# A change to a kernel

A Trainium2 kernel in Tile for eight cores. Each change is traced through the code before it is run; then its result is given, and at the end why.

## The inputs

From the reference program:

~~~python
D_MODEL = 1024
BATCH = 1
SEQ = 256
DEPTH = 2
HEAD_DIM = 64
ROPE_THETA = 10000.0
NORM_EPS = 1e-6
A_HEADS = 8
IDX_HEADS = 4
IDX_DIM = 64
IDX_TOPK_MAX = 256
B_HEADS = 8
B_KV_HEADS = 2
WINDOW = 128
C_HEADS = 8
MOBA_BLOCK = 256
MOBA_TOPK = 3
C_Q_CHUNK = 64
Q_BLOCK = 128
N_BRANCH = 3
BRANCH_WIDTH = 8 * HEAD_DIM
D_FF = 4 * D_MODEL
IN_SIZES = (
    A_HEADS * HEAD_DIM, HEAD_DIM, HEAD_DIM,
    IDX_HEADS * IDX_DIM, IDX_DIM, IDX_HEADS,
    B_HEADS * HEAD_DIM, B_KV_HEADS * HEAD_DIM, B_KV_HEADS * HEAD_DIM,
    C_HEADS * HEAD_DIM, C_HEADS * HEAD_DIM, C_HEADS * HEAD_DIM,
    N_BRANCH * D_MODEL,
)
N_IN = sum(IN_SIZES)
kernel_name = 'hybrid_dsa_swa_moba_gated_block'
_drawn_inputs = setup_float32
def setup_float32(seed: int = 0) -> dict:
    key = jax.random.key(0)
    ks = jax.random.split(key, 10)
    f32 = jnp.float32
    x = jax.random.normal(ks[0], (BATCH, SEQ, D_MODEL), f32)
    norm1 = 1.0 + 0.01 * jax.random.normal(ks[1], (DEPTH, D_MODEL), f32)
    w_in = jax.random.normal(ks[2], (DEPTH, D_MODEL, N_IN), f32) * D_MODEL ** -0.5
    sinks = 0.5 * jax.random.normal(ks[3], (DEPTH, B_HEADS), f32)
    w_branch = jax.random.normal(ks[4], (DEPTH, N_BRANCH, BRANCH_WIDTH, D_MODEL), f32) * BRANCH_WIDTH ** -0.5
    w_out = jax.random.normal(ks[5], (DEPTH, D_MODEL, D_MODEL), f32) * D_MODEL ** -0.5
    norm2 = 1.0 + 0.01 * jax.random.normal(ks[6], (DEPTH, D_MODEL), f32)
    w_ff1 = jax.random.normal(ks[7], (DEPTH, D_MODEL, D_FF), f32) * D_MODEL ** -0.5
    w_ff2 = jax.random.normal(ks[8], (DEPTH, D_FF, D_MODEL), f32) * D_FF ** -0.5
    norm_f = 1.0 + 0.01 * jax.random.normal(ks[9], (D_MODEL,), f32)
    return {'x': x, 'norm1': norm1, 'w_in': w_in, 'sinks': sinks, 'w_branch': w_branch,
            'w_out': w_out, 'norm2': norm2, 'w_ff1': w_ff1, 'w_ff2': w_ff2, 'norm_f': norm_f}
def setup_float32(seed=0):
    import zlib
    import numpy as np
    out = dict(_drawn_inputs(seed))
    spreads = {}
    factors = {'norm1': 3.817, 'sinks': 6.477, 'norm2': 4.346, 'norm_f': 5.637}
    for name, (base, spread) in spreads.items():
        noise = np.random.default_rng([zlib.crc32(name.encode()), seed]).standard_normal(out[name].shape)
        drawn = base * np.exp(spread * noise) if base else spread * noise
        out[name] = __import__('jax').numpy.asarray(drawn.astype(out[name].dtype))
    for name, factor in factors.items():
        out[name] = (out[name] * factor).astype(out[name].dtype)
    return out
def setup_inputs():
    return {k: jnp.asarray(v).astype(jnp.bfloat16) for k, v in setup_float32(0).items()}
~~~

## The kernel

This version passes the check below. Parts that the changes do not touch are left out, as marked.

~~~python
import numpy as np
import ml_dtypes
import concourse.bass as bass
from concourse import mybir
from concourse.expressions import smin
L = 2
EPS = 1e-6
BIG = 1e30
AF = mybir.ActivationFunctionType
OP = mybir.AluOpType
AX = mybir.AxisListType
BF = mybir.dt.bfloat16
F32 = mybir.dt.float32
# ... lines 14 to 20 stand in the diff
    return {
        "sinks": (None, a),
        "w_branch": (None, None, None, a),
        "w_out": (None, None, a),
        "norm2": (None, a),
        "w_ff1": (None, None, a),
# ... lines 27 to 29 left out
def _constants():
    i = np.arange(128)
    ident = np.eye(128, dtype=np.float32)
# ... lines 33 to 37 left out
    swap_t = swap.T.copy()
    zeros = np.zeros((128, 128), np.float32)
    ishift, sshift = zeros.copy(), zeros.copy()
    ishift[64:, :64] = np.eye(64)
    sshift[64:, :64] = swap_t[64:, 64:]
    tri = np.where(i[None, :] <= i[:, None], 0.0, -BIG).astype(np.float32)
    win = np.where(i[None, :] > i[:, None], 0.0, -BIG).astype(np.float32)
    ch = np.concatenate([ident, swap_t, ident / 8, swap_t / 8, ishift / 8, sshift / 8], axis=1)
    cb = np.concatenate([zeros, tri, win, tri], axis=1)
# ... lines 47 to 53 stand in the diff
        self.make, self.psum, self.tile = make, psum, None
        self.writers, self.readers = [], []
        self.users_left = 0
    def __getitem__(self, key):
        if self.tile is None:
            self.tile = self.make()
        return self.tile[key]
# ... lines 61 to 70 stand in the diff
        o = Op()
        o.impl, o.idx, o.bias, o.dma, o.gated = impl, len(self.ops), self.bias, dma, gated
        preds = {p.idx: p for p in after}
        for t in r:
            preds.update((p.idx, p) for p in t.writers)
        for t in w:
            preds.update((p.idx, p) for p in t.readers)
        o.preds, o.succs = list(preds.values()), []
        for p in o.preds:
            p.succs.append(o)
        o.tiles = list(dict.fromkeys([*r, *w]))
        for t in r:
            t.readers.append(o)
        for t in w:
            t.writers.append(o)
        for t in o.tiles:
            t.users_left += 1
        self.ops.append(o)
        return o
    def _delay(self, src_engine, o, dst_engine):
        if o.dma:
            return 0
        return self.SAME[src_engine] if src_engine == dst_engine else self.LAT[src_engine]
    def order(self):
        for o in reversed(self.ops):
            dur = min(d for _, d in o.impl.values())
# ... lines 97 to 106 stand in the diff
        avail = [o for o in self.ops if o.npred == 0]
        bank_free = [0.0] * self.banks
        out = []
        while avail:
            best = None
            for o in avail:
                need = sum(1 for t in o.tiles if t.psum and t not in live)
                if need > len(bank_free):
                    continue
# ... lines 116 to 118 left out
                for e, (_, dur) in o.impl.items():
                    t = max([free[e], b] + [done[p][1] + self._delay(done[p][0], p, e) for p in o.preds])
                    key = (t, -o.prio) if len(o.impl) == 1 else (t + 0.3 * dur, -o.prio)
                    if best is None or key < best[0]:
                        best = (key, o, e, t, dur)
            assert best is not None, "out of PSUM banks"
            _, o, e, t, dur = best
            avail.remove(o)
            for x in o.tiles:
                if x.psum and x not in live:
                    live.add(x)
                    bank_free.remove(min(bank_free))
            end = t + dur
# ... lines 132 to 138 stand in the diff
                if x.psum and x.users_left == 0:
                    bank_free.append(end + 200)
            for x in o.succs:
                x.npred -= 1
                if x.npred == 0:
                    avail.append(x)
            out.append((t, end, o, e))
        assert len(out) == len(self.ops)
        out.sort(key=lambda z: z[0])
        return out
def kernel(tc, ins, outs):
# ... lines 150 to 153 left out
    ch_d = nc.inline_tensor(ch_np, name="const_hf")
    cf_d = nc.inline_tensor(cf_np, name="const_f32")
    V, S, T, G = nc.vector, nc.scalar, nc.tensor, nc.gpsimd
    with (
        tc.sbuf_pool(name="keep", bufs=1) as kp,
        tc.sbuf_pool(name="work", bufs=2) as wk,
        tc.psum_pool(name="psum", bufs=8) as pp,
    ):
        def ps(dt=F32):
            return pp.tile([128, 512 if dt == F32 else 1024], dt, name="ps", tag="ps")
        xt = kp.tile([128, 2, 1024], BF, name="xt")
# ... lines 165 to 172 stand in the diff
        onesf = kp.tile([128, 128], F32, name="onesf")
        mhalf = kp.tile([128, 1], F32, name="mhalf")
        warm = kp.tile([128, 256], BF, name="warm")
        V.memset(warm[:], 1.0)
        G.affine_select(idt[:], warm[:, 0:128], pattern=[[-1, 128]], base=0, channel_multiplier=1, compare_op=OP.is_equal, fill=0.0)
        G.memset(mhalf[:], -0.5)
        V.memset(onesf[:], 1.0)
        nsk = kp.tile([128, 2], F32, name="nsk")
        skf = kp.tile([128, 2], F32, name="skf")
# ... lines 182 to 194 stand in the diff
        def token(nm):
            if nm not in tok:
                tok[nm] = LazyTile()
            return tok[nm]
        def load(nm, fn, dma, gated=True):
            return prog.op({"SP": (fn, 380)}, [], [token(nm)], dma=dma, gated=gated)
        def dma(dst, src):
            return lambda: nc.sync.dma_start(out=dst(), in_=src())
# ... lines 203 to 212 stand in the diff
        load("gq", dma(lambda: gq[0:1, :], lambda: ins["norm1"][1:2, bass.ds(pid * 128, 128)]), 3)
        load("gq", dma(lambda: gq[1:3, :], lambda: ins["norm2"][:, :]), 3)
        load("gq", dma(lambda: gq[3:4, :], lambda: ins["norm_f"].rearrange("(o p) -> o p", o=1)), 3)
        W = []
        def weights(l):
            w = kp.tile([128, 8, NW], BF, name=f"w{l}")
            wg = kp.tile([128, 8, 384], BF, name=f"wg{l}")
            wba = LazyTile(lambda: kp.tile([64, 8, 128], BF, name=f"wba{l}", tag="wba"))
            wbb = kp.tile([128, 8, 128], BF, name=f"wbb{l}")
            wo = LazyTile(lambda: kp.tile([128, 8, 128], BF, name=f"wo{l}", tag="wo"))
            f1 = LazyTile(lambda: kp.tile([128, 8, 512], BF, name=f"f1{l}", tag="f1"))
            f2 = LazyTile(lambda: kp.tile([128, 4, 1024], BF, name=f"f2{l}", tag="f2"))
            W.append((w, wg, wba, wbb, wo, f1, f2))
        for l in range(L):
            weights(l)
        def loads(l):
            w, wg, wba, wbb, wo, f1, f2 = W[l]
            wi = ins["w_in"][l].rearrange("(k p) c -> p k c", p=128)
            wb = ins["w_branch"]
            def ld(nm, dst, n, off):
                load((l, nm), dma(lambda: w[:, :, dst:dst + n], lambda: wi[:, :, off()]), n * 11.4 if n > 4 else 100)
            def at(off, n=64):
# ... lines 235 to 241 stand in the diff
            ld("pb0", 324, 64, at(lambda: pid * 64))
            ld("pb0", 388, 64, at(lambda: pid * 64 + 964))
            ld("pb1", 452, 64, at(lambda: pid * 64 + 1732))
            ld("pb1", 516, 64, at(lambda: pid * 64 + 2244))
            ld("pb2", 580, 64, lambda: slice(512, 576))
            ld("pb2", 644, 64, at(lambda: (pid >> 2) * 64 + 1476))
            for n in range(3):
                for h in range(2):
                    load((l, "g", n), dma(lambda n=n, h=h: wg[:, :, n * 128 + h * 64:n * 128 + h * 64 + 64],
# ... lines 251 to 263 left out
        recv, pay = {}, {}
        for l in range(L):
            for c in range(2):
# ... lines 267 to 271 left out
                for nm, np_, f, dt in specs:
                    recv[l, c, nm] = LazyTile(lambda t=kp.tile([np_, 8, f], dt, name=f"rv_{nm}{l}{c}"): t)
                    if nm == "f":
                        pay[l, c, nm] = LazyTile(lambda c=c: kp.tile([128, 8, 128], BF, name="pf", tag=f"xin{c}"))
                    else:
                        pay[l, c, nm] = LazyTile(lambda t=kp.tile([np_, f], dt, name=f"py_{nm}{l}{c}"): t)
        def work(shape, dt, name, c):
            return LazyTile(lambda: wk.tile(shape, dt, name=name, tag=f"{name}{c}", bufs=1))
        def keep(shape, dt, name):
            return LazyTile(lambda: kp.tile(shape, dt, name=name))
        def psum(dt=F32):
            return LazyTile(lambda: ps(dt), psum=True)
        def pe(fn, cols, r, w, after=()):
            return prog.op({"PE": (fn, cols * 0.54)}, r, w, after)
        def dve(fn, n, r, w, after=()):
            return prog.op({"DVE": (fn, n * 1.042 + 68)}, r, w, after)
        def act(fn, n, r, w, after=()):
            return prog.op({"ACT": (fn, n * 0.833 + 70)}, r, w, after)
        def pool(fn, dur, r, w):
            return prog.op({"POOL": (fn, dur)}, r, w)
        def copy(dst, src, n, r, w, fast=1):
            return prog.op({"DVE": (lambda: V.tensor_copy(dst(), src()), n * 1.042 / fast + 68),
                            "ACT": (lambda: S.copy(dst(), src()), n * 0.833 + 70)}, r, w)
        def scaled(dst, src, col, n, r, w, fast=1):
            return prog.op({"DVE": (lambda: V.tensor_scalar(dst(), src(), col(), None, OP.mult), n * 1.042 / fast + 68),
                            "ACT": (lambda: S.activation(dst(), src(), AF.Copy, scale=col()), n * 0.833 + 70)}, r, w)
        keys = list(recv)
        with tc.collective(replica_groups=GROUPS, shared_outs=[recv[k][:] for k in keys], sems=len(keys)) as cc:
            sem = dict(zip(keys, cc.sems))
            def exch(l, c, nm):
                dst, src = recv[l, c, nm], pay[l, c, nm]
                kw = dict(rearrange="R p S f -> S p R f") if nm == "f" else dict(repeat="R p f -> S p R f")
                def fn():
                    inc = cc.remote_dma_broadcast_einops(dst[:], src[:], remote_sem=sem[l, c, nm], **kw)
                    cc.wait_inc(sem[l, c, nm], inc, acquire=[dst[:]])
                prog.op({"POOL": (fn, 60)}, [src], [dst], dma=11 if nm in ("s1", "s2") else 364 if nm == "a" else 728)
            def mm(out, lhsT, rhs, start, stop):
                T.matmul(out, lhsT=lhsT, rhs=rhs, start=start, stop=stop, skip_group_check=True)
            g = keep([128, 8], F32, "g")
            gps = psum(BF)
# ... lines 312 to 336 stand in the diff
                dve(lambda: V.tensor_scalar(ss[:], ss[:], 1.0 / (1024 * 256), EPS / 256, OP.mult, OP.add), 1, [ss], [ss])
                tp2 = psum(BF)
# ... lines 339 to 350 stand in the diff
                pool(lambda: G.tensor_tensor(rc[:], ss[:], mhalf[:], OP.pow), 550, [ss], [rc])
# ... lines 352 to 358 stand in the diff
            def layer(c, l, xh, xl, th, tl, ss, xres):
                prog.bias = BIAS * (1 - c)
                nk = c + 1
                K = 128 * nk
                tk = ctok[c]
                w, wg, wba, wbb, wo, f1, f2 = W[l]
                hi = lambda k: xh[:, k, 0:128]
                lo = (lambda k: xl[:, k, 128:256]) if l == 0 else (lambda k: xl[:, k, :])
                if l > 0:
                    ss = mean(l - 1, c, "s2")
                rc = rsqrt(ss, c)
                pa = psum()
                last = []
                for e in range(2):
                    for h in range(2):
# ... lines 374 to 388 stand in the diff
                ih, il = pay[l, c, "ih"], pay[l, c, "il"]
                iq = work([128, 128], F32, "iq", c)
                dve(lambda: V.tensor_tensor(ih[:], pr[:, 0:128], rb[:], OP.mult), 128, [pr, rb], [ih])
                exch(l, c, "ih")
                dve(lambda: V.tensor_tensor(iq[:], pr[:, 0:128], rb[:], OP.mult), 128, [pr, rb], [iq])
                dve(lambda: V.tensor_tensor(il[:], iq[:], ih[:], OP.subtract), 128, [iq, ih], [il])
# ... lines 395 to 414 stand in the diff
                scaled(lambda: vv[:], lambda: pv[:, 4:196], lambda: rc[:], 192, [pv, rc], [vv])
                pb = psum()
                for t, off in enumerate((324, 452, 580)):
                    def fn(t=t, off=off):
                        for k in range(8):
                            mm(pb[:, t * 128:(t + 1) * 128], w[:, k, off:off + 128], hi(k), k == 0, k == 7)
                    pe(fn, 1024, [*th, xh, token((l, f"pb{t}"))], [pb])
                pbv = lambda: pb[:, 0:384].rearrange("p (t n) -> p t n", t=3)
                xc = work([128, 3, 128], HF, "xc", c)
# ... lines 424 to 443 left out
                pse = [psum(), psum()]
                def fs(part):
                    def fn():
                        for hh in range(2):
                            for j in range(nk):
                                for b in range(2):
                                    rows = slice(64 * b, 64 * b + 64)
                                    sq, sk_ = (hh, 4) if b == 0 else (5 - hh, 0)
                                    o_ = pse[b][:, hh * 256 + j * 128:hh * 256 + j * 128 + 128]
                                    if part == 0:
                                        mm(o_, recv[l, c, "ih"][rows, sq, :], kh[j][rows, sk_, :], hh == 0 and j == 0, False)
                                    else:
                                        mm(o_, recv[l, c, "ih"][rows, sq, :], kl[j][rows, sk_, :], False, False)
                                        mm(o_, recv[l, c, "il"][rows, sq, :], kh[j][rows, sk_, :], False, True)
                    return fn
                o1 = pe(fs(0), 3 * K, [recv[l, c, "ih"], *kh], pse)
                pe(fs(1), 5 * K, [recv[l, c, "ih"], recv[l, c, "il"], *kh, *kl], pse, [o1])
                rl = LazyTile(lambda: wk.tile([128, 4, K], F32, name="rl", tag=f"rl{c}", bufs=1))
# ... lines 462 to 473 stand in the diff
                def attend(b, p, masks, mdeps, after, extra):
                    def fn():
                        for i, m in enumerate(masks):
                            mm(p[:, 0:K], identb, m(), False, i == len(masks) - 1)
                    pe(fn, K * len(masks) + 120, [*mdeps], [p], after)
                    neg = work([128, 1], F32, f"ng{b}", c)
                    dve(lambda: V.reduce_max(neg[:], p[:, 0:K], axis=AX.X, negate=True), K, [p], [neg])
                    if extra:
                        dve(lambda: V.tensor_tensor(neg[:], neg[:], nsk[:, l:l + 1], OP.min), 1, [neg, nskt], [neg])
                    P = work([128, K], HF, f"P{b}", c)
                    rs = work([128, 1], F32, f"rs{b}", c)
                    act(lambda: S.activation(P[:], p[:, 0:K], AF.Exp, bias=neg[:], accum_out=rs[:]), K + 110, [p, neg], [P, rs])
                    if extra:
                        es = work([128, 1], F32, "es", c)
# ... lines 488 to 501 stand in the diff
                        for j in range(nk):
                            mm(po[olo:olo + 64, 0:128], kv[j][:, vo:vo + 64], PT[:, j * 128:(j + 1) * 128], j == 0, j == nk - 1)
                    pe(fn, K + 150, [PT, *kv], [po])
                pB, pC, pA = psum(), psum(), psum()
                o1 = pe(lambda: qk(pB, 64, 0, 2, True), 128 * nk, [r2, *k2], [pB])
                PTB = attend("b", pB, [lambda: mtri if c == 0 else mb1], [token("cb")], [o1], True)
                o1 = pe(lambda: qk(pC, 0, 1, 3, True), 128 * nk, [r2, *k2], [pC])
                PTC = attend("c", pC, [lambda: mtri if c == 0 else mc1], [token("cb")], [o1], False)
                po = psum()
                pvmm(po, 64, 64, PTB)
                pvmm(po, 0, 128, PTC)
                copy(lambda: pay[l, c, "bc"][:], lambda: po[:, 0:128], 128, [po], [pay[l, c, "bc"]])
                exch(l, c, "bc")
                pg = psum()
                for n in range(3):
                    def fn(n=n):
# ... lines 518 to 525 stand in the diff
                    dve(lambda: V.max(m8[:], sc[:]), K, [sc], [m8])
                    o2 = dve(lambda: V.match_replace(sc[:], m8[:], sc[:], -3e38), K, [sc, m8], [sc])
                    if it == 6:
                        gate_a = o2
                am = work([128, K], BF, "am", c)
                dve(lambda: V.tensor_scalar(am[:], sc[:], -2e38, -BIG, OP.is_gt, OP.mult), K // 2, [sc], [am])
                masks = ([lambda: mtri] if c == 0 else []) + [lambda: am[:]]
                o1 = pe(lambda: qk(pA, 0, 0, 2, True), 128 * nk, [r2, *k2], [pA], [gate_a])
                PTA = attend("a", pA, masks, [am, token("cb")], [o1], False)
                poa = psum()
                pvmm(poa, 0, 0, PTA)
                copy(lambda: pay[l, c, "a"][:], lambda: poa[0:64, 0:128], 128, [poa], [pay[l, c, "a"]])
                exch(l, c, "a")
                rbc, rva = recv[l, c, "bc"], recv[l, c, "a"]
                uB, uC, uA = psum(), psum(), psum()
                def fu():
                    for r in range(8):
# ... lines 543 to 560 stand in the diff
                xg1 = work([128, 128], F32, "xg1", c)
                scaled(lambda: xg1[:], lambda: xres[:], gcol(1 + l), 128, [xres, gs], [xg1])
                pw = psum()
                rm = recv[l, c, "m"]
                def fw():
                    for k in range(8):
# ... lines 567 to 573 stand in the diff
                def send_sq(xv, nms):
                    sq = work([128, 128], F32, "sq", c)
                    act(lambda: S.activation(sq[:], xv[:], AF.Square), 128, [xv], [sq])
                    pq = psum()
                    pe(lambda: T.matmul(pq[:, 0:1], lhsT=sq[:], rhs=onesf[:, 0:1], start=True, stop=True), 240, [sq], [pq])
                    copy(lambda: pay[l, c, nms][:], lambda: pq[:, 0:1], 1, [pq], [pay[l, c, nms]])
# ... lines 580 to 586 left out
                for t in range(4):
                    def fn(t=t):
                        for k in range(8):
                            mm(ph[t // 2][:, (t % 2) * 128:(t % 2) * 128 + 128], f1[:, k, t * 128:(t + 1) * 128], rx[:, k, :], k == 0, k == 7)
# ... lines 591 to 604 left out
                for kk in range(2):
                    for half in range(2):
                        def fn(half=half, kk=kk):
                            for d in range(4):
                                dd = half * 4 + d
                                for k in range(2):
                                    mm(pz[half][:, d * 128:(d + 1) * 128], f2[:, 2 * kk + k, dd * 128:(dd + 1) * 128], hid[kk][:, k, :],
                                       kk == 0 and d == 0 and k == 0, kk == 1 and k == 1)
# ... lines 613 to 651 left out
            def back(c):
                prog.bias = BIAS * (1 - c)
                xf = recv[L - 1, c, "x2"]
                rc = rsqrt(mean(L - 1, c, "s2"), c)
                pt = psum(HF)
                def fn():
                    for k in range(8):
                        T.transpose(pt[:, k * 128:(k + 1) * 128], xf[:, k, :], identh)
                pe(fn, 1024, [xf], [pt])
                of = LazyTile(lambda: wk.tile([128, 1024], BF, name="of", tag=f"rl{c}", bufs=1))
# ... lines 662 to 670 stand in the diff
            dve(lambda: V.tensor_scalar(gs[:, 0:4], gps2[:, 0:4], 1.0 / 16, None, OP.mult), 4, [gps2], [gs])
            dve(lambda: V.tensor_scalar(gs[:, 5:7], gps2[:, 1:3], 1.0 / 32, None, OP.mult), 2, [gps2], [gs])
            nskt = LazyTile()
            dve(lambda: V.tensor_copy(skf[:], sk[:]), 2, [token("sk")], [nskt])
            dve(lambda: V.tensor_scalar(nsk[:], sk[:], -1.0, None, OP.mult), 2, [token("sk")], [nskt])
            for l in range(L):
                if l:
                    prog.bias = 0.0
# ... lines 679 to 702 left out
~~~

## The check

Each version is built for the chip and then run in the instruction-level simulator with its race detector on. The run must end, and the outputs must be finite and agree with the reference within bounds. A version can fail by a data race, a semaphore race, a deadlock, NaN or inf, wrong values, a read of memory that it has not written, or a refusal by the build. The simulator fills memory that was never written with NaN and refuses most reads of bytes that still belong to an earlier tile. Tile gives a tile its slot at its first write; tiles of one tag take their slots in the order in which the code first writes them, while other ready work may be reordered; a deadlock over slots is found when the kernel is built.

## Change 1, to the kernel above

~~~diff
--- before.py
+++ after.py
@@ -14,7 +14,7 @@
 HF = mybir.dt.float16
 GROUPS = [list(range(8))]
 NW = 708
-GATE_FROM = 5000.0
+GATE_FROM = 7000.0
 BIAS = 7000.0
 def input_shard_spec():
     a = ("core_a", "core_b", "hbm")
@@ -47,7 +47,9 @@
     inv = 1.0 / (10000.0 ** (np.arange(0, 64, 2, dtype=np.float32) / 64.0))
     ang = (np.arange(256, dtype=np.float32)[None, :] * inv.astype(np.float32)[:, None]).astype(np.float32)
     cos, sin = np.cos(ang), np.sin(ang)
-    cf = np.concatenate([np.tile(cos, (4, 1)), np.tile(sin, (4, 1)), swap_t, ident], axis=1)
+    cos, sin = np.tile(cos, (4, 1)), np.tile(sin, (4, 1))
+    cf = np.concatenate([cos[:, :128], sin[:, :128], swap_t, cos[:, 128:], sin[:, 128:]], axis=1)
+    ch = np.concatenate([ch, cos, sin], axis=1)
     return cb.astype(ml_dtypes.bfloat16), ch.astype(np.float16), cf.astype(np.float32)
 class LazyTile:
     def __init__(self, make=None, psum=False):
@@ -61,10 +63,10 @@
 class Op:
     __slots__ = ("impl", "preds", "succs", "tiles", "idx", "prio", "npred", "bias", "dma", "gated")
 class Program:
-    LAT = {"PE": 230, "DVE": 170, "ACT": 210, "POOL": 170, "SP": 0}
-    SAME = {"PE": 0, "DVE": 120, "ACT": 130, "POOL": 60, "SP": 0}
-    DMA_LEAD = {"POOL": 450, "SP": 650, "ACT": 650}
-    DMA_DONE = {"POOL": 400, "SP": 900, "ACT": 900}
+    LAT = {"PE": 198, "DVE": 145, "ACT": 170, "POOL": 80, "SP": 0}
+    SAME = {"PE": 0, "DVE": 127, "ACT": 140, "POOL": 60, "SP": 0}
+    DMA_LEAD = {"POOL": 270, "SP": 650, "ACT": 650}
+    DMA_DONE = {"POOL": 330, "SP": 900, "ACT": 900}
     def __init__(self, banks):
         self.ops, self.banks, self.bias = [], banks, 0.0
     def op(self, impl, r=(), w=(), after=(), dma=0.0, gated=False):
@@ -97,10 +99,8 @@
             e = next(iter(o.impl))
             if o.dma:
                 dur += self.DMA_LEAD[e] + o.dma + self.DMA_DONE[e]
-            o.prio = dur + max((self._delay(e, o, next(iter(x.impl))) + x.prio for x in o.succs), default=0)
+            o.prio = dur + max((self._delay(e, o, next(iter(x.impl))) + x.prio for x in o.succs), default=o.bias)
             o.npred = len(o.preds)
-        for o in self.ops:
-            o.prio += o.bias
         free = {e: 0.0 for e in self.LAT}
         dma_free = 0.0
         done, live = {}, set()
@@ -132,7 +132,7 @@
             free[e] = end
             if o.dma:
                 dma_free = max(dma_free, end + self.DMA_LEAD[e]) + o.dma
-                end = dma_free + self.DMA_DONE[e]
+                end = dma_free + self.DMA_DONE[e] + (600.0 if o.gated and t > 14000 else 0.0)
             done[o] = (e, end)
             for x in o.tiles:
                 x.users_left -= 1
@@ -165,8 +165,9 @@
         xo = kp.tile([128, 2, 128], BF, name="xo")
         idt = kp.tile([128, 128], BF, name="idt")
         cb = kp.tile([128, 512], BF, name="cb")
-        ch = kp.tile([128, 768], HF, name="ch")
-        cf = kp.tile([128, 768], F32, name="cf")
+        ch = kp.tile([128, 1280], HF, name="ch")
+        cf = kp.tile([128, 640], F32, name="cf")
+        identf = kp.tile([128, 128], F32, name="identf")
         gr = kp.tile([8, 128], BF, name="gr")
         gq = kp.tile([4, 128], BF, name="gq")
         sk = kp.tile([128, 2], BF, name="sk")
@@ -182,13 +183,14 @@
         xin = ins["x"][0].rearrange("(c p) d -> p c d", p=128)
         nc.sync.dma_start(out=xt[:, 0], in_=xin[:, 0])
         nc.scalar.dma_start(out=gr[:], in_=ins["norm1"][0].rearrange("(k p) -> k p", p=128))
-        nc.scalar.dma_start(out=cf[:], in_=cf_d[:, :])
+        nc.scalar.dma_start(out=cf[:, 0:384], in_=cf_d[:, 0:384])
         pid = nc.sync.partition_id()
         identb, identh, swp = idt[:], ch[:, 0:128], ch[:, 128:256]
         ident8, swp8, ishift8, sshift8 = (ch[:, 256 + 128 * i:384 + 128 * i] for i in range(4))
         mtri, mc1, mb1 = cb[:, 128:256], cb[:, 0:256], cb[:, 256:512]
-        cosT, sinT = cf[:, 0:256], cf[:, 256:512]
-        swpf, identf = cf[:, 512:640], cf[:, 640:768]
+        cosf, sinf = (cf[:, 0:128], cf[:, 384:512]), (cf[:, 128:256], cf[:, 512:640])
+        cosh, sinh = ch[:, 768:1024], ch[:, 1024:1280]
+        swpf = cf[:, 256:384]
         ctok = [slice(0, 128), slice(128, 256)]
         prog = Program(7)
         tok = {}
@@ -203,10 +205,12 @@
         prog.op({"SP": (lambda: None, 380)}, [], [token("x0")], dma=780)
         prog.op({"ACT": (lambda: None, 700)}, [], [token("gr")], dma=11)
         prog.op({"POOL": (lambda: None, 1400)}, [], [token("id")])
-        prog.op({"ACT": (lambda: None, 700)}, [], [token("cf")], dma=1160)
+        prog.op({"ACT": (lambda: None, 700)}, [], [token("cf0")], dma=580)
+        prog.op({"POOL": (lambda: G.tensor_copy(identf[:], idt[:]), 400)}, [token("id")], [token("idf")])
         prog.op({"SP": (lambda: None, 950)}, [], [])
         load("x1", dma(lambda: xt[:, 1], lambda: xin[:, 1]), 780)
-        load("ch", dma(lambda: ch[:], lambda: ch_d[:, :]), 600)
+        load("cf1", dma(lambda: cf[:, 384:640], lambda: cf_d[:, 384:640]), 390)
+        load("ch", dma(lambda: ch[:], lambda: ch_d[:, :]), 980)
         load("cb", dma(lambda: cb[:], lambda: cb_d[:, :]), 400)
         load("sk", dma(lambda: sk[:], lambda: ins["sinks"].rearrange("l o -> o l").broadcast_to([128, 2])), 56)
         load("xo", dma(lambda: xo[:], lambda: ins["x"][0, :, bass.ds(pid * 128, 128)].rearrange("(c p) d -> p c d", p=128)), 364)
@@ -235,7 +239,7 @@
                 return lambda: bass.ds(off(), n)
             ld("idx", 0, 64, at(lambda: smin(pid * 64 + 640, 896)))
             ld("idx", 64, 64, at(lambda: smin(1088 - pid * 64, 896)))
-            ld("v", 128, 4, lambda: slice(960, 964))
+            ld("iw", 128, 4, lambda: slice(960, 964))
             ld("v", 132, 64, lambda: slice(576, 640))
             ld("v", 196, 64, at(lambda: (pid >> 2) * 64 + 1604))
             ld("v", 260, 64, at(lambda: pid * 64 + 2756))
@@ -312,25 +316,45 @@
             pe(lambda: T.transpose(gps[:, 0:8], gr[:], identb[0:8, 0:8]), 128, [token("gr"), token("id")], [gps])
             dve(lambda: V.tensor_scalar(g[:], gps[:, 0:8], 1.0 / 16, None, OP.mult), 8, [gps], [g])
             kst = {}
+            spare = W[1][0][:].rearrange("p k n -> p (k n)")
+            prod = lambda: spare[:, 0:2048].bitcast(F32).rearrange("p (k n) -> p k n", k=8)
+            whi = lambda: spare[:, 2048:3072].bitcast(HF).rearrange("p (k n) -> p k n", k=8)
+            wlo = lambda: spare[:, 3072:4096].rearrange("p (k n) -> p k n", k=8)
+            w1t = [token((1, n)) for n in ("idx", "iw", "v", "pb0", "pb1", "pb2")]
+            iwt = keep([128, 8, 4], F32, "iwt")
+            iwh = keep([128, 8, 4], HF, "iwh")
+            iwl = keep([128, 8, 4], BF, "iwl")
+            wht, wlt = [LazyTile(), LazyTile()], [LazyTile(), LazyTile()]
+            def fold():
+                w0 = W[0][0]
+                gb = lambda e, n, m: g[:, e:e + n].unsqueeze(2).to_broadcast([128, n, m])
+                for i, e in enumerate((0, 4)):
+                    pt_ = LazyTile()
+                    dve(lambda e=e: V.tensor_tensor(prod()[:, e:e + 4], w0[:, e:e + 4, 0:128], gb(e, 4, 128), OP.mult),
+                        512, [token((0, "idx")), g, *w1t], [pt_])
+                    act(lambda e=e: S.copy(whi()[:, e:e + 4], prod()[:, e:e + 4]), 512, [pt_, *w1t], [wht[i]])
+                    prog.op({en: (lambda e=e, q=q: q.tensor_tensor(wlo()[:, e:e + 4], prod()[:, e:e + 4], whi()[:, e:e + 4], OP.subtract), d)
+                             for en, q, d in (("DVE", V, 600), ("POOL", G, 1230))}, [pt_, wht[i], *w1t], [wlt[i]])
+                dve(lambda: V.tensor_tensor(iwt[:], w0[:, :, 128:132], gb(0, 8, 4), OP.mult), 32, [token((0, "iw")), g], [iwt])
+                dve(lambda: V.tensor_copy(iwh[:], iwt[:]), 32, [iwt], [iwh])
+                dve(lambda: V.tensor_tensor(iwl[:], iwt[:], iwh[:], OP.subtract), 32, [iwt, iwh], [iwl])
             def front(c):
                 prog.bias = BIAS * (1 - c)
                 tx = token(f"x{c}")
                 tp = psum(BF)
-                xhl = LazyTile(lambda: kp.tile([128, 8, 256], HF, name=f"xin{c}", tag=f"xin{c}"))
-                xg = LazyTile(lambda: wk.tile([128, 8, 128], F32, name="xg", tag=f"rl{c}", bufs=1))
+                xh_t = LazyTile(lambda: kp.tile([128, 8, 128], HF, name=f"xin{c}", tag=f"xin{c}"))
+                xb_t = LazyTile(lambda: wk.tile([128, 8, 128], BF, name="xb", tag=f"rl{c}", bufs=1))
                 def tr():
                     for k in range(8):
                         T.transpose(tp[:, k * 128:(k + 1) * 128], xt[:, c, k * 128:(k + 1) * 128], identb)
                 pe(tr, 1024, [tx, token("id")], [tp])
                 tpv = lambda e: tp[:].rearrange("p (k t) -> p k t", k=8)[:, e:e + 4]
-                xh, xl = [LazyTile(), LazyTile()], [LazyTile(), LazyTile()]
-                xgt = [LazyTile(), LazyTile()]
+                xh, xb = [LazyTile(), LazyTile()], [LazyTile(), LazyTile()]
                 for i, e in enumerate((0, 4)):
-                    dve(lambda e=e: V.tensor_tensor(xg[:, e:e + 4], tpv(e), g[:, e:e + 4].unsqueeze(2).to_broadcast([128, 4, 128]), OP.mult),
-                        512, [tp, g], [xg, xgt[i]])
-                    act(lambda e=e: S.copy(xhl[:, e:e + 4, 0:128], xg[:, e:e + 4]), 512, [xgt[i]], [xhl, xh[i]])
-                    prog.op({en: (lambda e=e, q=q: q.tensor_tensor(xhl[:, e:e + 4, 128:256], xg[:, e:e + 4], xhl[:, e:e + 4, 0:128], OP.subtract), d)
-                             for en, q, d in (("DVE", V, 600), ("POOL", G, 1230))[:c + 1]}, [xgt[i], xh[i]], [xhl, xl[i]])
+                    act(lambda e=e: S.copy(xb_t[:, e:e + 4], tpv(e)), 512, [tp], [xb_t, xb[i]])
+                    gb = lambda e=e: g[:, e:e + 4].unsqueeze(2).to_broadcast([128, 4, 128])
+                    prog.op({en: (lambda e=e, q=q, gb=gb: q.tensor_tensor(xh_t[:, e:e + 4], xb_t[:, e:e + 4], gb(), OP.mult), d)
+                             for en, q, d in (("DVE", V, 600), ("POOL", G, 1230))}, [xb[i], xb_t, g], [xh_t, xh[i]])
                 ss = keep([128, 1], F32, f"ss{c}")
                 junk = LazyTile(lambda: kp.tile([128, 1024], BF, name="junk", tag="f2"))
                 act(lambda: S.activation(junk[:], xt[:, c, :], AF.Square, accum_out=ss[:]), 1100, [tx, token("f2")], [ss, junk])
@@ -339,12 +363,12 @@
                 pe(lambda: T.transpose(tp2[:, 0:128], xo[:, c, :], identb), 128, [token("xo")], [tp2])
                 xres = keep([128, 128], F32, f"xr{c}")
                 copy(lambda: xres[:], lambda: tp2[:, 0:128], 128, [tp2], [xres])
-                return xhl, xhl, xh, xl, ss, xres
+                return xh_t, xb_t, xh, xb, ss, xres
             def mean(l, c, nm):
                 ss = work([128, 1], F32, "ss", c)
                 sj = work([128, 8], F32, "sj", c)
                 dve(lambda: V.tensor_scalar(sj[:], recv[l, c, nm][:, :, 0], 1.0 / (1024 * 256), EPS / 256, OP.mult, OP.add, accum_out=ss[:]),
-                    70, [recv[l, c, nm]], [ss, sj])
+                    8, [recv[l, c, nm]], [ss, sj])
                 return ss
             def rsqrt(ss, c):
                 rc = work([128, 1], F32, "rc", c)
@@ -352,7 +376,7 @@
                 return rc
             def rowbc(col, c):
                 dg = work([128, 128], F32, "dg", c)
-                scaled(lambda: dg[:], lambda: identf, lambda: col[:], 128, [col, token("cf")], [dg])
+                scaled(lambda: dg[:], lambda: identf[:], lambda: col[:], 128, [col, token("idf")], [dg])
                 p = psum()
                 pe(lambda: T.matmul(p[:, 0:128], lhsT=onesf[:], rhs=dg[:], start=True, stop=True), 512, [dg], [p])
                 return p
@@ -374,15 +398,21 @@
                         def fn(e=e, h=h):
                             for k in range(4 * h, 4 * h + 4):
                                 mm(pa[:, 0:128], w[:, k, 0:128], (lo if e else hi)(k), e == 0 and k == 0, e == 1 and k == 7)
+                        if l == 0:
+                            def fn(e=e, h=h):
+                                for k in range(4 * h, 4 * h + 4):
+                                    mm(pa[:, 0:128], (wlo if e else whi)()[:, k], xl[:, k, :], e == 0 and k == 0, e == 1 and k == 7)
+                            last = [pe(fn, 512, [tl[h], xl, (wlt if e else wht)[h], *w1t], [pa], last)]
+                            continue
                         src = (tl if e else th)
                         last = [pe(fn, 512, [src[h], xl if e else xh, token((l, "idx"))], [pa], last)]
                 isn = work([128, 128], F32, "isn", c)
                 ic = work([128, 128], F32, "ic", c)
-                dve(lambda: V.tensor_tensor(isn[:], pa[:, 0:128], sinT[:, tk], OP.mult), 128, [pa, token("cf")], [isn])
-                dve(lambda: V.tensor_tensor(ic[:], pa[:, 0:128], cosT[:, tk], OP.mult), 128, [pa, token("cf")], [ic])
+                dve(lambda: V.tensor_tensor(isn[:], pa[:, 0:128], sinf[c], OP.mult), 128, [pa, token(f"cf{c}")], [isn])
+                dve(lambda: V.tensor_tensor(ic[:], pa[:, 0:128], cosf[c], OP.mult), 128, [pa, token(f"cf{c}")], [ic])
                 pr = psum()
-                o1 = pe(lambda: mm(pr[:, 0:128], swpf, isn[:], True, False), 512, [isn], [pr])
-                pe(lambda: mm(pr[:, 0:128], identf, ic[:], False, True), 512, [ic], [pr], [o1])
+                o1 = pe(lambda: mm(pr[:, 0:128], swpf, isn[:], True, False), 512, [isn, token("cf0")], [pr])
+                pe(lambda: mm(pr[:, 0:128], identf[:], ic[:], False, True), 512, [ic, token("idf")], [pr], [o1])
                 pbc = rowbc(rc, c)
                 rb = work([128, 128], F32, "rb", c)
                 act(lambda: S.copy(rb[:], pbc[:, 0:128]), 128, [pbc], [rb])
@@ -395,20 +425,32 @@
                 exch(l, c, "il")
                 cosr = work([128, 128], HF, "cosr", c)
                 sinr = work([128, 128], HF, "sinr", c)
-                dve(lambda: V.tensor_tensor(sinr[:], sinT[:, tk], pbc[:, 0:128], OP.mult), 128, [pbc], [sinr])
-                dve(lambda: V.tensor_tensor(cosr[:], cosT[:, tk], pbc[:, 0:128], OP.mult), 128, [pbc], [cosr])
+                rh = work([128, 128], HF, "rh", c)
+                copy(lambda: rh[:], lambda: pbc[:, 0:128], 128, [pbc], [rh])
+                dve(lambda: V.tensor_tensor(sinr[:], sinh[:, tk], rh[:], OP.mult), 64, [rh, token("ch")], [sinr])
+                dve(lambda: V.tensor_tensor(cosr[:], cosh[:, tk], rh[:], OP.mult), 64, [rh, token("ch")], [cosr])
                 b3 = lambda t: t[:].unsqueeze(1).to_broadcast([128, 3, 128])
                 pv = psum()
                 def fv(e):
                     def fn():
                         for k in range(8):
-                            if e == 0:
+                            if l == 0:
+                                mm(pv[:, 0:4], xl[:, k, :], (iwl if e else iwh)[:, k, :], e == 0 and k == 0, e == 1 and k == 7)
+                            elif e == 0:
                                 mm(pv[:, 0:196], hi(k), w[:, k, 128:324], k == 0, False)
                             else:
                                 mm(pv[:, 0:4], lo(k), w[:, k, 128:132], False, k == 7)
                     return fn
-                o1 = pe(fv(0), 1600, [*th, xh, token((l, "v"))], [pv])
-                pe(fv(1), 380, [*tl, xl], [pv], [o1])
+                if l == 0:
+                    o1 = pe(fv(0), 380, [*tl, xl, iwh], [pv])
+                    o1 = pe(fv(1), 380, [*tl, xl, iwl], [pv], [o1])
+                    def fv2():
+                        for k in range(8):
+                            mm(pv[:, 4:196], hi(k), w[:, k, 132:324], k == 0, k == 7)
+                    pe(fv2, 1600, [*th, xh, token((l, "v"))], [pv], [o1])
+                else:
+                    o1 = pe(fv(0), 1600, [*th, xh, token((l, "v")), token((l, "iw"))], [pv])
+                    pe(fv(1), 380, [*tl, xl], [pv], [o1])
                 iwc = work([128, 4], F32, "iwc", c)
                 copy(lambda: iwc[:], lambda: pv[:, 0:4], 4, [pv], [iwc])
                 vv = keep([128, 192], HF, f"v{l}{c}")
@@ -462,12 +504,12 @@
                 rt = [LazyTile(), LazyTile()]
                 for e in range(2):
                     act(lambda e=e: S.activation(rl[:, 2 * e:2 * e + 2], pse[e][:].rearrange("p (h n) -> p h n", h=2)[:, :, 0:K], AF.Relu),
-                        2 * K, [pse[e]], [rl, rt[e]])
+                        2 * K, [pse[e]], [rl, rt[e]] + ([xl] if l == 0 else []))
                 sc = work([128, K], F32, "sc", c)
                 cm = mtri if c == 0 else mc1
                 for i in range(4):
                     dve(lambda i=i: V.scalar_tensor_tensor(sc[:], rl[:, i], iwc[:, i:i + 1], cm if i == 0 else sc[:], OP.mult, OP.add),
-                        K, [rt[i // 2], iwc, token("cb")] + ([sc] if i else []) + ([rl] if i == 3 else []), [sc])
+                        K + 60, [rt[i // 2], iwc, token("cb")] + ([sc] if i else []) + ([rl] if i == 3 else []), [sc])
                 def qk(p, lo_, tq, tkk, start):
                     for j in range(nk):
                         mm(p[:, j * 128:(j + 1) * 128], r2[lo_:lo_ + 64, tq, :], k2[j][lo_:lo_ + 64, tkk, :], start and j == 0, False)
@@ -488,14 +530,14 @@
                         act(lambda: S.activation(es[:], skf[:, l:l + 1], AF.Exp, bias=neg[:]), 1, [neg, nskt], [es])
                         dve(lambda: V.tensor_tensor(rs[:], rs[:], es[:], OP.add), 1, [rs, es], [rs])
                     dve(lambda: V.reciprocal(rs[:], rs[:]), 8, [rs], [rs])
-                    scaled(lambda: P[:], lambda: P[:], lambda: rs[:], K, [P, rs], [P], 3)
+                    scaled(lambda: P[:], lambda: P[:], lambda: rs[:], K, [P, rs], [P], nk)
                     pt = psum(HF)
                     def ft():
                         for j in range(nk):
                             T.transpose(pt[:, j * 128:(j + 1) * 128], P[:, j * 128:(j + 1) * 128], identh)
                     pe(ft, K, [P], [pt])
                     PT = work([128, K], HF, f"PT{b}", c)
-                    copy(lambda: PT[:], lambda: pt[:, 0:K], K, [pt], [PT])
+                    copy(lambda: PT[:], lambda: pt[:, 0:K], K, [pt], [PT], nk)
                     return PT
                 def pvmm(po, olo, vo, PT):
                     def fn():
@@ -518,8 +560,9 @@
                         for k in range(8):
                             mm(pg[:, n * 128:(n + 1) * 128], wg[:, k, n * 128:(n + 1) * 128], hi(k), k == 0, k == 7)
                     pe(fn, 1024, [*th, xh, token((l, "g", n))], [pg])
-                z = work([128, 3, 128], F32, "z", c)
-                dve(lambda: V.tensor_tensor(z[:], pg[:, 0:384].rearrange("p (t n) -> p t n", t=3), b3(rb), OP.mult), 384, [pg, rb], [z])
+                z = work([128, 3, 128], HF, "z", c)
+                act(lambda: S.copy(z[:], pg[:, 0:384].rearrange("p (t n) -> p t n", t=3)), 384, [pg], [z])
+                dve(lambda: V.tensor_tensor(z[:], z[:], b3(rh), OP.mult), 192, [z, rh], [z])
                 act(lambda: S.activation(z[:], z[:], AF.Tanh, scale=0.5), 384, [z], [z])
                 m8 = work([128, 8], F32, "m8", c)
                 for it in range(8):
@@ -543,18 +586,18 @@
                         mm(uC[:, 0:128], wbb[0:64, r, :], rbc[0:64, r, :], r == 0, r == 7)
                         mm(uB[:, 0:128], wbb[64:128, r, :], rbc[64:128, r, :], r == 0, r == 7)
                 pe(fu, 1300, [rbc, token((l, "wbb"))], [uB, uC])
-                m1 = work([128, 128], F32, "m1", c)
-                m2 = work([128, 128], F32, "m2", c)
-                m3 = work([128, 128], F32, "m3", c)
+                m1 = work([128, 128], HF, "m1", c)
+                m2 = work([128, 128], HF, "m2", c)
+                m3 = work([128, 128], HF, "m3", c)
                 dve(lambda: V.scalar_tensor_tensor(m1[:], z[:, 1, :], 1.0, uB[:, 0:128], OP.add, OP.mult), 128, [z, uB], [m1])
                 dve(lambda: V.scalar_tensor_tensor(m2[:], z[:, 2, :], 1.0, uC[:, 0:128], OP.add, OP.mult), 128, [z, uC], [m2])
-                dve(lambda: V.tensor_tensor(m1[:], m1[:], m2[:], OP.add), 128, [m1, m2], [m1])
+                dve(lambda: V.tensor_tensor(m1[:], m1[:], m2[:], OP.add), 64, [m1, m2], [m1])
                 def fa():
                     for r in range(8):
                         mm(uA[:, 0:128], wba[:, r, :], rva[:, r, :], r == 0, r == 7)
                 pe(fa, 1100, [rva, token("wba")], [uA])
                 dve(lambda: V.scalar_tensor_tensor(m3[:], z[:, 0, :], 1.0, uA[:, 0:128], OP.add, OP.mult), 128, [z, uA], [m3])
-                dve(lambda: V.tensor_tensor(pay[l, c, "m"][:], m1[:], m3[:], OP.add), 128, [m1, m3], [pay[l, c, "m"]])
+                dve(lambda: V.tensor_tensor(pay[l, c, "m"][:], m1[:], m3[:], OP.add), 64, [m1, m3], [pay[l, c, "m"]])
                 exch(l, c, "m")
                 def gcol(i):
                     return lambda: gs[:, i:i + 1]
@@ -567,7 +610,7 @@
                         mm(pw[:, 0:128], wo[:, k, :], rm[:, k, :], k == 0, k == 7)
                 pe(fw, 1024, [rm, token("wo")], [pw])
                 px1 = pay[l, c, "x1"]
-                dve(lambda: V.scalar_tensor_tensor(px1[:], pw[:, 0:128], gs[:, 5 + l:6 + l], xg1[:], OP.mult, OP.add), 128, [pw, xg1, gs], [px1])
+                dve(lambda: V.scalar_tensor_tensor(px1[:], pw[:, 0:128], gs[:, 5 + l:6 + l], xg1[:], OP.mult, OP.add), 188, [pw, xg1, gs], [px1])
                 exch(l, c, "x1")
                 x1 = keep([128, 128], F32, f"x1{l}{c}")
                 dve(lambda: V.scalar_tensor_tensor(x1[:], pw[:, 0:128], 0.5, xres[:], OP.mult, OP.add), 128, [pw, xres], [x1])
@@ -662,9 +705,13 @@
                 dve(lambda: V.tensor_scalar(of[:, 0:512], pt[:, 0:512], rc[:], None, OP.mult), 512, [pt, rc], [of])
                 act(lambda: S.activation(of[:, 512:1024], pt[:, 512:1024], AF.Copy, scale=rc[:]), 512, [pt, rc], [of])
                 prog.op({"SP": (lambda: nc.sync.dma_start(out=out[0, ctok[c], :], in_=of[:]), 380)}, [of], [], dma=780)
-            st = [front(0), front(1)]
+            st = [front(0)]
             prog.bias = 0.0
             loads(0)
+            prog.bias = BIAS
+            fold()
+            st.append(front(1))
+            prog.bias = 0.0
             gs = keep([128, 7], F32, "gs")
             gps2 = psum(BF)
             pe(lambda: T.transpose(gps2[:, 0:4], gq[:], identb[0:4, 0:4]), 128, [token("gq")], [gps2])
~~~

### Trace

1. The hunks, in order.
- Constants: `GATE_FROM` 7000; `cf` becomes 640 wide (cos0, sin0, swap, cos1, sin1); `ch` grows to 1280 with fp16 cos and sin.
- Program: `LAT`, `SAME`, DMA timings, priority rule, and 600 extra for late gated loads.
- Tiles: `ch`, `cf`, new `identf`; `cf` is loaded in two parts under tokens `cf0` and `cf1`; `identf` is copied by POOL under `idf`.
- `ld("iw", 128, 4, ...)` gets its own token.
- `fold()`: scratch `prod`, `whi`, `wlo` inside layer 1's `w` tile; new `iwt`, `iwh`, `iwl`.
- `front`: `xh_t` (tag `xin{c}`) and `xb_t` (tag `rl{c}`) replace `xhl` and `xg`.
- Layer: `pa` and `pv` matmuls for l == 0, rope operands, `rh`, fp16 `z`, `m1` to `m3`, and cost numbers.
- Tail: `front(0)`, `loads(0)`, `fold()`, `front(1)`, where both fronts used to come before `loads(0)`.

2. Constants. `cf` has 5 × 128 = 640 columns. `cosf` takes 0:128 and 384:512, `sinf` takes 128:256 and 512:640, and `swpf` takes 256:384. `ch` has 768 + 256 + 256 = 1280, and `cosh`, `sinh` start at 768 and 1024. The eager ACT DMA fills 0:384 and `load("cf1", ...)` fills 384:640. For c = 1 the `isn` and `ic` ops read `token("cf1")`, and the `pr` matmuls name `cf0` and `idf`. Every column has a writer under the token that its reader names.

3. `identf` is written by `G.tensor_copy(identf[:], idt[:])`, SBUF to SBUF, legal for GpSimd. It reads `token("id")`, and `rowbc` reads `token("idf")`. Closed.

4. Fold scratch. The `w` tile has 8 × 708 = 5664 bf16 elements per partition. `prod` uses 0:2048 as 1024 fp32, `whi` 2048:3072 and `wlo` 3072:4096. They are disjoint and inside the tile. Could layer 1's weight DMA overwrite them early? Each fold op, and each l == 0 `pa` op, lists `*w1t` as reads. A later `load((1, "idx"), ...)` writes that token and takes `preds.update((p.idx, p) for p in t.readers)`. The names idx, iw, v, pb0, pb1, pb2 cover all loads into `w`. Closed, given that layer 1's loads are traced after those readers; that call lies in left-out lines.

5. Fold inputs. `loads(0)` is traced before `fold()`, so `token((0, "idx"))` and `token((0, "iw"))` already have writers. First trip e = 0: k 0 to 3 of `prod`, copied to `whi`, residual to `wlo`; second trip e = 4: k 4 to 7. `pa` half h reads `wht[h]` or `wlt[h]`. x is bf16 and is held exactly in `xb_t`, so (whi + wlo)·x carries the gain in the weights. The fp16 × bf16 operand mix has two 2-byte types. Values hold.

6. `pv` at l == 0. `fv(0)` runs eight matmuls with `iwh` into columns 0:4, the first with start; `fv(1)` adds eight with `iwl`, the last with stop. Then `fv2` starts a group on 4:196 in the same bank. Does its start destroy columns 0:4? The Trainium skill's PSUM page says that the first matmul clears bits over the bank, not data. Nothing accumulates into 0:4 afterwards, since `fv2` is ordered behind `[o1]`. Closed.

7. Tag `rl{c}`. `xb_t` holds that slot and `rl` takes it next. `[rl, rt[e]] + ([xl] if l == 0 else [])` makes the Relu a writer of `xl`, hence after all of its readers: both conversions to `xh_t`, `pa`, and `pv`. Those readers do not need `rl`. Closed.

8. `front` operands. ACT reads PSUM `tp`; the multiply that may go to POOL reads only SBUF (`xb_t`, `g`). That is legal for GpSimd, which must not touch PSUM. The fold's POOL choice also works only on SBUF. `z` goes PSUM to SBUF on ACT, then times `b3(rh)` on DVE; `rh` is written earlier by `copy`. Space shrinks on balance: `xin{c}` halves, `z` and `m1` to `m3` halve, and `ch` grows by 1 KiB.

9. The reordered tail. What did `front` rely on by coming before `loads(0)`? The unchanged lines are `junk = LazyTile(lambda: kp.tile([128, 1024], BF, name="junk", tag="f2"))` and `act(... accum_out=ss[:]), 1100, [tx, token("f2")], [ss, junk])`. The tag `f2` in `kp` (`bufs=1`) is one slot, shared with `f2 = LazyTile(lambda: kp.tile([128, 4, 1024], BF, name=f"f2{l}", tag="f2"))`. Naming the token as read orders the Square before a load of `f2` only if that load is traced later.

10. Where is layer 0's `f2` loaded? The exact call is in left-out lines, but `loads(l)` unpacks `w, wg, wba, wbb, wo, f1, f2 = W[l]`, and nothing printed elsewhere loads it. With the load inside `loads(0)`, the old order was junk(0), junk(1), load f2(0): the load waited on both readers.

11. The new order by hand. `front(0)` registers junk(0) as a reader of `token("f2")`. `loads(0)` registers the f2(0) load as a writer, with junk(0) as predecessor. `front(1)` registers junk(1): by `for t in r: preds.update((p.idx, p) for p in t.writers)` it now follows the f2(0) load. So the slot's first writes are emitted as junk(0), f2(0), junk(1).

12. Can junk(1) get the slot? It needs f2(0)'s release, which depends on every accessor of that tile. Those include the layer 0 `mm(pz[half]..., f2[:, 2 * kk + k, ...], hid[kk]...)` of both chunks. Chunk 1's `hid` needs its layer 0 `x1`. That needs `rc = rsqrt(ss, c)` with `ss` = `ss1`, and `ss1` is the `accum_out` of the same Square that writes junk(1).

13. The cycle is: Square of chunk 1 waits for f2(0)'s release; the release waits for chunk 1's layer 0 `pz` matmuls; those wait through `hid`, `rb` and `rc` for `ss1`; `ss1` is written by that Square. Could a different schedule avoid it? The predecessor edge fixes f2(0)'s load before junk(1) whatever the priorities, and `bufs=1` gives no second slot. The home-made scheduler sees no loop, since its edges hold no slot; Tile's allocation does.

14. Other moves in that hunk: `xin1` and `rl1` first writes still precede chunk 1's later tiles of those tags, and `g` exists before the fold. No second fault appears. The cost changes can reorder ops and change the engine that an op takes; `bank_free` outcomes cannot be formed from the printed lines.

15. Weighing. The fold, the split loads and the fp16 changes hold up. The move of `front(1)` behind `loads(0)` inverts the order between its scratch in tag `f2` and layer 0's FFN weights, and closes a slot cycle that holds on every schedule. It rests on `f2` being loaded in `loads`, as its unpacking there indicates. The forecast is a deadlock over the `f2` slot, found at build time.

Verdict before the run: it deadlocks (chance of passing: 14 in 100).

### Result

The version deadlocked.

~~~text
concourse.bass_interp.DeadlockException: Deadlock detected!
Tile junk_335 (needed by I-337, InstActivation from kernel.py::360) is waiting for a slot of tag 'f2' of pool 'keep' (bufs=1); all of that tag's slots are held by f20_251.
If the tiles on a line above must be live at the same time, raise bufs= for their tag or give some of them another tag.
Core 0, ins I-357, InstDMACopy from kernel.py::204 deadlocked waiting for instruction I-337, InstActivation from kernel.py::360 to complete in instruction I-357
Core 0, ins I-358, InstTensorScalarPtr from kernel.py::361 deadlocked waiting for instruction I-337, InstActivation from kernel.py::360 to complete in instruction I-358
Core 0, ins I-361, InstTensorTensor from kernel.py::412 deadlocked waiting for instruction I-358, InstTensorScalarPtr from kernel.py::361 to start in instruction I-361
Core 0, ins I-363, InstTensorTensor from kernel.py::375 deadlocked waiting for instruction I-358, InstTensorScalarPtr from kernel.py::361 to complete in instruction I-363
Core 0, ins I-365, InstTensorCopy from kernel.py::339 deadlocked waiting for instruction I-361, InstTensorTensor from kernel.py::412 to start in instruction I-365
Core 0, ins I-366, InstDMACopy from kernel.py::204 deadlocked waiting for instruction I-358, InstTensorScalarPtr from kernel.py::361 to complete in instruction I-366
Core 0, ins I-366, InstDMACopy from kernel.py::204 deadlocked waiting for instruction I-357, InstDMACopy from kernel.py::204 to start in instruction I-366
Core 0, ins I-369, InstTensorTensor from kernel.py::421 deadlocked waiting for instruction I-365, InstTensorCopy from kernel.py::339 to start in instruction I-369
Core 0, ins I-370, InstMatmult from kernel.py::313 deadlocked waiting for instruction I-361, InstTensorTensor from kernel.py::412 to complete in instruction I-370
Core 0, ins I-372, InstTensorTensor from kernel.py::423 deadlocked wait
~~~

## Trying a fix

Steps 9 to 13 found this: junk_335 is chunk 1's Square output, f20_251 layer 0's `f2`, and I-337 the Square whose ss1 that weight's release needs. Giving `junk` its own tag ends the slot wait and keeps the moved `front(1)`; the printed message is cut.

~~~diff
--- before.py
+++ after.py
@@ -357,5 +357,5 @@
                              for en, q, d in (("DVE", V, 600), ("POOL", G, 1230))}, [xb[i], xb_t, g], [xh_t, xh[i]])
                 ss = keep([128, 1], F32, f"ss{c}")
-                junk = LazyTile(lambda: kp.tile([128, 1024], BF, name="junk", tag="f2"))
+                junk = LazyTile(lambda: kp.tile([128, 1024], BF, name="junk", tag="junk"))
                 act(lambda: S.activation(junk[:], xt[:, c, :], AF.Square, accum_out=ss[:]), 1100, [tx, token("f2")], [ss, junk])
                 dve(lambda: V.tensor_scalar(ss[:], ss[:], 1.0 / (1024 * 256), EPS / 256, OP.mult, OP.add), 1, [ss], [ss])
~~~

The two `junk` tiles then share a slot with each other only; the second waits just for the first Square. The read of `token("f2")` stays as an ordering edge, so the emitted order and the PSUM bank count are unchanged. The new slot costs 2 KiB per partition, while the halved `xin0`, `xin1` and `rl0` alone free 6 KiB against under 2 KiB of additions. The residual risk is a race or wrong values that the deadlock hid. Chance of passing: 86 in 100.

The patched version passed the check.

The run confirms that the patch cures the fault for the check; it was not run on a chip. The layer 0 weight's release no longer holds up chunk 1's Square. The patch gives up slot sharing, 2 KiB per partition. The kept read of `token("f2")` still places that Square behind the weight load in the home-made order, though no shared bytes need it. Tracing `front(1)` before `loads(0)` would restore the old order of first writes.

## Why change 1 failed

A slot of a tag stays with a tile until all of that tile's accessors are done, and `bufs=1` leaves no other. In the kernel before the change, both Squares were readers of `token("f2")` before the weight load wrote it, so both scratch tiles came before layer 0's weights. The change traced chunk 1's Square after that load. A separate tag makes that order unnecessary.

On a chip. The build stops while the instructions are being ordered, so no program exists and nothing reaches a chip.

The trace in hindsight. The forecast was right. Step 11 decided it, and steps 12 and 13 close the cycle.

Step 4 says too much in one place: not each fold op lists `*w1t`, since the three that form `iwt`, `iwh` and `iwl` do not. They do not touch the scratch in layer 1's `w` tile, so the step's conclusion is unchanged. Step 10 rested on a left-out line, the load of layer 0's `f2` inside `loads(0)`; the message supports it, since the tile held the slot while chunk 1's Square waited. Step 4 likewise assumed where layer 1's loads are traced, which no run shows directly. The values in steps 5 and 6 were not run in the failing version, because the build stopped; the patched version keeps those lines and passed. No second fault showed, as step 14 expected.

To carry over. When a block that writes scratch in a single-slot tag is moved past the code that loads a long-lived tile of that tag, recheck which is written first. Then check whether any accessor of the long-lived tile depends on a result of the scratch's writer.
